# A change to a kernel

A Trainium2 kernel in Tile. Each change is traced through the code before it is run; then its result is given, and at the end why.

## The inputs

From the reference program:

~~~python
D_MODEL = 1024
BATCH = 1
SEQ = 256
DEPTH = 4
GRID_W = 64
CTX_LEN = 256
N_MIXERS = 3
ALPHA = (2 * DEPTH) ** 0.25
BETA = (8 * DEPTH) ** -0.25
LN_EPS = 1e-5
SCAN_BLOCK = 128
S5_GROUP = 16
S5_GROUPS = D_MODEL // S5_GROUP
S5_STATE = 64
ML_INNER = 2 * D_MODEL
ML_HEADS = 4
ML_HEAD_DIM = ML_INNER // ML_HEADS
ML_CONV = 3
CV_KERNEL = 31
FFN_HIDDEN = ((8 * D_MODEL // 3 + 255) // 256) * 256
FFN_CONV = 3
N_S5_LAYERS = (DEPTH + 2) // 3
N_ML_LAYERS = (DEPTH + 1) // 3
N_CV_LAYERS = DEPTH // 3
kernel_name = 'hybrid_s5_mlstm_conformer_prefix_trunk'
F32 = jnp.float32
~~~

The reference program's inputs, by name, type and shape:

~~~text
x: float32 [1, 256, 1024]
c: float32 [1, 1024]
ctx: float32 [1, 256, 1024]
c_ctx: float32 [1024]
mod_w: float32 [4, 1024, 6144]
mod_b: float32 [4, 6144]
post_ln_g: float32 [4, 2, 1024]
post_ln_b: float32 [4, 2, 1024]
ffn_w_gate: float32 [4, 1024, 2816]
ffn_w_up: float32 [4, 1024, 2816]
ffn_conv_w: float32 [4, 3, 3, 2816]
ffn_conv_b: float32 [4, 2816]
ffn_w_down: float32 [4, 2816, 1024]
s5_lambda_re: float32 [2, 2, 64, 64]
s5_lambda_im: float32 [2, 2, 64, 64]
s5_log_dt: float32 [2, 2, 64]
s5_b_re: float32 [2, 2, 64, 64, 16]
s5_b_im: float32 [2, 2, 64, 64, 16]
s5_c_re: float32 [2, 2, 64, 16, 64]
s5_c_im: float32 [2, 2, 64, 16, 64]
s5_d: float32 [2, 1024]
s5_w_glu: float32 [2, 1024, 2048]
s5_b_glu: float32 [2, 2048]
ml_w_up: float32 [1, 1024, 4096]
ml_conv_w: float32 [1, 3, 2048]
ml_conv_b: float32 [1, 2048]
ml_w_q: float32 [1, 2048, 2048]
ml_w_k: float32 [1, 2048, 2048]
ml_w_v: float32 [1, 2048, 2048]
ml_w_gates: float32 [1, 3, 2048, 16]
ml_b_gates: float32 [1, 16]
ml_gn_g: float32 [1, 2048]
ml_skip: float32 [1, 2048]
ml_w_down: float32 [1, 2048, 1024]
cv_w_in: float32 [1, 1024, 2048]
cv_b_in: float32 [1, 2048]
cv_dw_w: float32 [1, 31, 1024]
cv_dw_b: float32 [1, 1024]
cv_ln_g: float32 [1, 1024]
cv_ln_b: float32 [1, 1024]
cv_w_out: float32 [1, 1024, 1024]
cv_b_out: float32 [1, 1024]
~~~

## The kernel

This version passes the check below. Parts that the changes do not touch are left out, as marked.

~~~python
import math
from collections import deque
from contextlib import ExitStack
import numpy as np
import concourse.bass as bass
import concourse.tile as tile
from concourse import mybir
F32 = mybir.dt.float32
F32R = mybir.dt.float32r
AF = mybir.ActivationFunctionType
ALU = mybir.AluOpType
P = 128
D = 1024
DEPTH = 4
KD = D // P
FH = 2816
NF = FH // P
E = 2048
KE = E // P
NH = 4
HD = 512
G = 64
GS = 16
ALPHA = (2 * DEPTH) ** 0.25
EPS = 1e-5
NEG = -1e30
TWO_PI = 2.0 * math.pi
MAGIC = 12582912.0
# ... lines 29 to 31 left out
CTX, LAT = 0, 1
NB = 64 * 64
NH16 = 6
WHL = 5
W32 = 5
NF5 = 8
NKEEP = 3
PE_TAPS = (0, -2, 2, -4, 4, -6, 6)
POOL_TAPS = (-15, 15, -14, 14, -13, 13, -12, 12)
def rd(ap):
    return ap.bitcast(F32)
def view(ap, dims, off=0):
    return bass.AP(tensor=ap.tensor, offset=ap.offset + off, ap=[list(ap.ap[0])] + [list(d) for d in dims])
class Trunk:
    def __init__(self, ctx, tc, A, out):
        self.tc, self.nc, self.A, self.out = tc, tc.nc, A, out
        ep = lambda **k: ctx.enter_context(tc.tile_pool(**k))
# ... lines 49 to 57 left out
        c = self.cp.tile([P, 560], F32, name="consts")
        nc.sync.dma_start(c, A["consts"])
        self.ident = c[:, 0:128]
# ... lines 61 to 68 left out
        self.lncol = self.cp.tile([P, 2 * DEPTH, 2, KD], F32, name="lncol")
        nc.sync.dma_start(self.lncol, A["lncol"])
        self.mods = {}
        cc = self.cp.tile([P, KD, 2], F32, name="ccin")
        nc.sync.dma_start(cc, A["cc"])
        self.cs = self.cp.tile([P, KD, 32], F32, name="cs")
# ... lines 75 to 84 left out
    def fill(self, n=1):
        for _ in range(n):
            if self.fillers:
                self.fillers.popleft()()
    def drain(self):
        self.fill(len(self.fillers))
    def mm(self, name="mm"):
        return self.pm.tile([P, 512], F32, tag="mm", name=name)
    def acc(self, name="acc"):
        return self.pa.tile([P, 512], F32, tag="acc", name=name)
    def f5(self, name):
        return self.sp.tile([P, 512], F32, tag="f5", name=name, bufs=NF5)
    def slot(self, name, dt=F32):
        return self.hp.tile([P, 4096], dt, tag="h", name=name, bufs=NH16)
    def quarters(self, name, dt=F32R):
        st = {"n": 0}
        def get(_=None):
            i = st["n"] % 4
            if i == 0:
                st["t"] = self.slot(name, dt).rearrange("p (a n) -> p a n", a=4)
            st["n"] += 1
            q = st["t"][:, i]
            return q.rearrange("p (h n) -> p h n", h=2) if dt == F32R else q
        return get
    def zt(self, name):
        return self.zp.tile([P, D], F32, tag="z", name=name, bufs=4)
    def eng(self, n, rate_g=2.1, base_g=150.0, rate_v=1.04, base_v=70.0):
        v, g = self.load["V"] + n * rate_v + base_v, self.load["G"] + n * rate_g + base_g
        if v <= g:
            self.load["V"] = v
            return self.nc.vector
        self.load["G"] = g
        return self.nc.gpsimd
    def lo(self, out, src, hi, e=None):
        if e is None:
            e = self.lo_pat[self.lo_n % len(self.lo_pat)]
            self.lo_n += 1
        (self.nc.vector if e == "V" else self.nc.gpsimd).tensor_tensor(out=out, in0=src, in1=rd(hi), op=ALU.subtract)
    def split(self, src, hi, lo, e=None, he="A"):
        nc = self.nc
        if he == "A":
            nc.scalar.copy(hi, src)
        elif he == "V":
            nc.vector.tensor_copy(hi, src)
        else:
            nc.gpsimd.tensor_scalar(out=hi, in0=src, scalar1=1.0, scalar2=None, op0=ALU.mult)
        self.lo(lo, src, hi, e)
    def wraw(self, src, tag="w32", bufs=W32):
        w = self.wp.tile([P, 1024], F32, tag=tag, name=tag, bufs=bufs)
        dst = w if len(src.shape) == 2 else w.rearrange("p (k n) -> p k n", k=src.shape[1])
        self.last_w = self.nc.sync.dma_start(dst, src)
        return w
    def wload(self, src):
        w = self.wraw(src)
        hl = self.wp.tile([P, 2, 1024], F32R, tag="whl", name="whl", bufs=WHL)
        self.split(w, hl[:, 0], hl[:, 1])
        return hl
    def mm3(self, ps, wh, wl, xh, xl, first, last):
        mm = self.nc.tensor.matmul
        mm(ps, wh, xh, start=first, stop=False)
        mm(ps, wh, xl, start=False, stop=False)
        mm(ps, wl, xh, start=False, stop=last)
    def dense(self, outs, X, spans):
        for a, b in spans:
            for ps, hls in outs:
                nk = len(X)
                kc = nk // len(hls)
                for k in range(nk):
                    w = hls[k // kc].rearrange("p h (k n) -> p h k n", k=kc)[:, :, k % kc]
                    x = X[k]
                    self.mm3(ps[:, a:b], w[:, 0], w[:, 1], x[:, 0, a:b], x[:, 1, a:b], k == 0, k == nk - 1)
# ... lines 156 to 174 left out
        def mms(t):
            ts = slice(t * P, (t + 1) * P)
            res = []
            for half in range(2):
                ps = self.acc(f"tl{t}")
                for k in range(nk):
                    w = hls[k][:, :, half * 512:(half + 1) * 512]
                    self.mm3(ps, X[k][:, 0, ts], X[k][:, 1, ts], w[:, 0], w[:, 1], k == 0, k == nk - 1)
                res.append(ps)
            return res
        return self.close(tts, mms, lambda t, r: [emit(t, half, r[half]) for half in range(2)], end)
    def close(self, tts, mms, emit, end, X=None):
        R, z, hdst, nxt = end
        if nxt and X is None:
            X = nxt["begin"]()
        pend, outs = None, []
# ... lines 191 to 209 left out
    def mod_units(self, l, order=(1, 0, 2, 4, 3, 5), ring=("w32", W32), late=False):
        nc, A = self.nc, self.A
        st = {}
        def begin():
            col = self.cp.tile([P, 6, KD, 2], F32, tag="mcol", name=f"mcol{l}", bufs=2)
            self.mods[l] = (col, self.dp.tile([4, D], F32, name=f"grow{l}"))
        def unit(v, k):
            if k == 0:
                mb = self.sp.tile([P, 256], F32, tag="mb", name="mb", bufs=1)
                nc.sync.dma_start(mb, A["modb"][l, v])
                st[v] = (mb, self.mm(f"mod{v}"))
            mb, ps = st[v]
            w = self.wraw(A["modw"][l, k * P:(k + 1) * P, v * D:(v + 1) * D], *ring)
            for q in range(4):
                nc.tensor.matmul(ps[32 * q:32 * q + 32, 0:256], self.cs[:, k, :], w[:, q * 256:(q + 1) * 256],
                                 start=(k == 0), stop=(k == KD - 1), skip_group_check=True)
        def finish(v):
            mb, ps = st.pop(v)
            col, grow = self.mods[l]
            r = self.sp.tile([P, 256], F32, tag="mrow", name=f"mrow{v}", bufs=1)
# ... lines 230 to 245 left out
    def ucols(self, l, sub, fold):
# ... lines 247 to 251 left out
        ab = self.cp.tile([P, 2, KD, 2], F32, tag="ucol", name=f"ucol{l}{sub}", bufs=2)
# ... lines 253 to 258 left out
    def ut_pair(self, part, n, cols, X):
# ... lines 260 to 263 left out
        for k in range(KD):
# ... lines 265 to 267 left out
            u = self.sp.tile([P, 256], F32, tag="u2", name="u2", bufs=2)
# ... lines 269 to 277 left out
    def norm(self, dst, src, width, e="A"):
        nc = self.nc
        ns = (width + 511) // 512
        st = self.sp.tile([P, 2, 6], F32, tag="st", name="st", bufs=4)
        for i in range(ns):
            nc.vector.bn_stats(st[:, i, :], src[:, i * 512:(i + 1) * 512])
        mv = self.sp.tile([P, 4], F32, tag="mv", name="mv", bufs=4)
# ... lines 285 to 293 left out
    def rows(self, l, sub, tts):
# ... lines 295 to 297 left out
        R = {}
# ... lines 299 to 308 left out
    def resid(self, R, z, hsrc, t, half, ps, first, bias=None):
# ... lines 310 to 324 left out
    def post(self, R, z, t, dst):
        nc = self.nc
        if dst(t) is None:
            return
        e, q = (nc.vector, nc.sync) if self.final else (nc.gpsimd, nc.gpsimd)
        for half in range(2):
            hs = slice(half * 512, half * 512 + 512)
            hh = self.f5("hh")
            e.tensor_tensor(out=hh, in0=z[t][:, hs], in1=R["lng"][:, hs], op=ALU.mult)
            e.tensor_tensor(out=hh, in0=hh, in1=R["lnb"][:, hs], op=ALU.add)
            q.dma_start(dst(t)[:, hs], hh)
    def hdram(self, name):
        h = self.dp.tile([4, P, D], F32, name=name)
        return lambda t: h[t]
    def ffn(self, l, X, tts, hsrc, hdst, pool, nxt, mid=None):
        nc, A = self.nc, self.A
        lat = 0 not in tts
# ... lines 342 to 344 left out
        cw = self.sp.tile([P, NF, 10], F32, tag="cw", name="cw", bufs=1)
# ... lines 346 to 364 left out
        def part(f0, f1, first, ts=tts, hook=None):
            def emit(t, half, ps):
                self.resid(R, z, hsrc, t, half, ps, first)
            self.natural([hid[f] for f in range(f0, f1)],
                         lambda half, k: A["fdn"][l, half, f0 + k:f0 + k + 2].rearrange("k p n -> p k n"), ts, emit, hook)
        def end(ts, hook=None):
            part(12, 18, False, ts, hook)
            if hook:
                hook(8)
            return self.tail([hid[f] for f in range(18, 22)], lambda k: A["fdn"][l, :, 18 + k].rearrange("h p n -> p h n"), ts,
                             lambda t, half, ps: self.resid(R, z, hsrc, t, half, ps, False), (R, z, hdst, nxt))
        gu((0, 1), True)
        gu(range(2, 12))
        R = self.rows(l, 1, tts)
# ... lines 379 to 384 left out
        steps = deque(mid(z))
        def hook(n=2):
            for _ in range(min(n, len(steps))):
                steps.popleft()()
# ... lines 389 to 396 left out
        def tap(out, src, i):
            nc.vector.scalar_tensor_tensor(out=out, in0=src, scalar=w[:, i:i + 1], in1=out, op0=ALU.mult, op1=ALU.add)
# ... lines 399 to 415 left out
    def conformer(self, l, X, hsrc, hdst, pool, nxt):
        nc, A = self.nc, self.A
        V = nc.vector
        hact, dact, yact = self.quarters("hx"), self.quarters("dg"), self.quarters("cvy")
        cw = self.sp.tile([P, KD, 32], F32, tag="cw", name="cvw", bufs=1)
        nc.sync.dma_start(cw, A["cvdw"])
        cb = self.sp.tile([P, KD, 4], F32, tag="cb", name="cvb", bufs=1)
# ... lines 423 to 427 left out
        def span(o):
            return max(0, -o), 256 - max(0, o)
# ... lines 430 to 452 left out
            def prod(dst, o):
                a, b = span(o)
                nc.scalar.activation(s2(dst)[:, :, a:b], s2(hm)[:, :, a + o:b + o], AF.Copy, scale=cw[:, i, o + 15:o + 16])
# ... lines 456 to 491 left out
        Y = []
# ... lines 493 to 505 left out
    def finish(self, l, Y, src, tsrc, hsrc, hdst, nxt, bias=None):
        R = self.rows(l, 0, range(4))
        z = {t: self.zt(f"z{t}") for t in range(4)}
        self.natural(Y[:-4], src, range(4), lambda t, half, ps: self.resid(R, z, hsrc, t, half, ps, True, bias))
        X = self.tail(Y[-4:], tsrc, range(4), lambda t, half, ps: self.resid(R, z, hsrc, t, half, ps, False),
                      (R, z, hdst, nxt))
        return X, z
    def mlstm(self, l, X, hsrc, hdst, pool, nxt):
        nc, A = self.nc, self.A
        V = nc.vector
# ... lines 516 to 518 left out
        mc = self.sp.tile([P, KE, 6], F32, tag="cw", name="mlcol", bufs=1)
        nc.sync.dma_start(mc, A["mlcol"])
        bg = self.sp.tile([8, 2], F32, tag="bg", name="bg", bufs=1)
        nc.sync.dma_start(bg, A["mlbg"])
        dt = lambda n, *s: self.dp.tile([*s, P, 512], F32, name=n)
        xs, bs, vs, ss = dt("xs", KE), dt("bs", KE), dt("vs", NH, 4), dt("ss", NH, 4)
        us = self.dp.tile([KD, P, 2, 512], F32, name="us")
        for k in range(KD):
            nc.sync.dma_start(us[k], rd(X[k]))
        hc = self.sp.tile([P, KE, 2], F32, tag="hc", name="hc", bufs=1)
        V.tensor_scalar(out=hc, in0=mc[:, :, 4:6], scalar1=0.5, scalar2=None, op0=ALU.mult)
# ... lines 530 to 557 left out
        def gates(which, e, rhs_list, last):
            q = e % 4
            for j, r in enumerate(rhs_list):
                nc.tensor.matmul(gp[32 * q:32 * q + 16, :], wg[:, which, e, :], r, start=first[q],
                                 stop=last and j == len(rhs_list) - 1, skip_group_check=True)
                first[q] = False
# ... lines 564 to 639 left out
        def zunit(n=1):
            for _ in range(n):
                e = next(zn, None)
                if e is None:
                    return
                if not zst:
                    zst["t"] = self.slot("zz").rearrange("p (a n) -> p a n", a=8)
                pz = self.mm("pz")
                self.dense([(pz, [self.wload(A["mlup"][e, 1])])], X2, [(0, 512)])
                th = f5("th")
                nc.scalar.activation(th, pz, AF.Tanh, scale=0.5)
                V.scalar_tensor_tensor(out=zst["t"][:, e % 8], in0=th, scalar=1.0, in1=pz, op0=ALU.add, op1=ALU.mult)
        r8s = self.quarters("r8", F32)
        r8b = deque()
        def r8(name):
            if not r8b:
                q = r8s()
                r8b.extend([q[0:8, 0:512], q[0:8, 512:1024]])
            return r8b.popleft()
        gsb = f5("gsb")
        nc.gpsimd.memset(gsb, 0.0)
        for q in range(4):
            nc.scalar.copy(gsb[32 * q:32 * q + 16], gp[32 * q:32 * q + 16])
        gi, gf = r8("gi"), r8("gf")
        for fold, dst, j in ((self.foldi, gi, 0), (self.foldf, gf, 1)):
            ps = self.mm("gfold")
            nc.tensor.matmul(ps[0:8, :], fold, gsb, start=True, stop=True)
            V.tensor_scalar(out=dst, in0=ps[0:8, :], scalar1=bg[:, j:j + 1], scalar2=None, op0=ALU.add)
        zunit(pool["z0"])
        t1, t2, lf, Fc, g8, m8 = (r8(f"r{i}") for i in range(6))
        a8 = self.sp.tile([8, 512], F32, tag="a8", name="a8", bufs=1)
        V.tensor_scalar(out=t1, in0=gf, scalar1=-1.0, scalar2=None, op0=ALU.mult)
        V.tensor_tensor(out=t1, in0=t1, in1=gf, op=ALU.min)
        nc.scalar.activation(t2, t1, AF.Exp)
        nc.scalar.activation(t2, t2, AF.Ln, bias=1.0)
        V.tensor_scalar(out=t1, in0=gf, scalar1=0.0, scalar2=None, op0=ALU.min)
        V.tensor_tensor(out=lf, in0=t1, in1=t2, op=ALU.subtract)
        V.memset(t1, 1.0)
        def scan(out, d0, d1, init, op0, op1, bwd):
            if not bwd:
                V.tensor_tensor_scan(out=out, data0=d0, data1=d1, initial=init, op0=op0, op1=op1)
                return
            for a, b in ((0, 256), (256, 512)):
                ini = init if a == 0 else out[:, 0:1]
                rv = lambda x: view(x, [[-1, 256]], off=b - 1)
                V.tensor_tensor_scan(out=rv(out), data0=rv(d0), data1=rv(d1), initial=ini, op0=op0, op1=op1)
        Fb, gb = r8("Fb"), r8("gb")
        def both(dst, tmpb, d0, d1, init, op0, op1):
            scan(dst, d0, d1, init, op0, op1, False)
            scan(tmpb, d0, d1, init, op0, op1, True)
            V.tensor_scalar(out=dst, in0=dst, scalar1=self.dmask[:, 0:1], scalar2=None, op0=ALU.mult)
            V.scalar_tensor_tensor(out=dst, in0=tmpb, scalar=self.dmask[:, 1:2], in1=dst, op0=ALU.mult, op1=ALU.add)
        both(Fc, Fb, t1, lf, 0.0, ALU.mult, ALU.add)
        V.tensor_tensor(out=a8, in0=gi, in1=Fc, op=ALU.subtract)
        both(g8, gb, t1, a8, 0.0, ALU.mult, ALU.max)
        V.tensor_tensor(out=m8, in0=Fc, in1=g8, op=ALU.add)
        nc.scalar.activation(m8, m8, AF.Exp, scale=-1.0)
        V.tensor_scalar(out=g8, in0=g8, scalar1=-1.0, scalar2=None, op0=ALU.mult)
        gm = self.cp.tile([P, 4, 2, 8], F32, name="gm")
        ps = self.mm("gmt")
        for t in range(4):
            for j, src in enumerate((g8, m8)):
                o = (t * 2 + j) * 8
                nc.tensor.transpose(ps[:, o:o + 8], src[:, t * P:(t + 1) * P], self.ident[0:8, 0:8])
        V.tensor_copy(gm.rearrange("p a b c -> p (a b c)"), ps[:, 0:64])
        Y = []
        yact = self.quarters("Y")
        def stage_a(hd):
            ab = []
            for d in range(2):
                ps = self.mm("abc")
                nc.tensor.matmul(ps, view(self.ident[0:8], [[0, P]], off=d * 4 + hd), a8, start=True, stop=True)
                fd = zt2("fd")
                full, diag = fd[:, 0], fd[:, 1]
                nc.scalar.copy(full, ps)
                nc.gpsimd.tensor_tensor(out=diag.rearrange("p (b n) -> p b n", b=4),
                                        in0=full.rearrange("p (b n) -> p b n", b=4),
                                        in1=self.tri[d].unsqueeze(1).to_broadcast([P, 4, P]), op=ALU.add)
                ab.append((full, diag))
            VV = []
            for s in range(4):
                v = f5("vr")
                nc.sync.dma_start(v, vs[hd, s])
                if s % 2 == 0:
                    v2 = self.wp.tile([P, 2, 1024], F32R, tag="whl", name="V", bufs=WHL)
# ... lines 725 to 728 left out
        def stage_w(hd, t, ab):
# ... lines 730 to 732 left out
            den = self.sp.tile([P, 8], F32, tag="den", name="den", bufs=3)
            ws = []
            for d in range(2):
# ... lines 736 to 741 left out
                else:
                    rng = {0: [(128, 256)], 1: [], 2: [(0, 256), (384, 512)], 3: [(0, 256)]}[t]
                    lo, hi = {0: (0, 256), 1: (128, 256), 2: (0, 512), 3: (0, 512)}[t]
                    if t == 3:
                        nc.gpsimd.memset(w[:, 256:384], 0.0)
                for a, b in rng:
                    nc.scalar.activation(w[:, a:b], full[:, a:b], AF.Exp, bias=bias)
# ... lines 749 to 764 left out
        def stage_t(t, pw, pt):
            for s in range(2 if t < 2 else 4):
                nc.tensor.transpose(pt[s][:, t * P:(t + 1) * P], pw[:, s * P:(s + 1) * P], self.ident)
        def stage_p(pt):
            PT = []
            pact = self.quarters("PT")
            for s in range(4):
                a = 0 if s < 2 else 256
                x = pact()
                self.split(pt[s][:, a:], x[:, 0, a:], x[:, 1, a:], e="V")
                PT.append(x)
            return PT
        def stage_v(t, PT, VV):
            nb = 2 if t < 2 else 4
            ts = slice(t * P, (t + 1) * P)
            ps = self.mm("pv")
            for s in range(nb):
                self.mm3(ps, PT[s][:, 0, ts], PT[s][:, 1, ts], VV[s][:, 0], VV[s][:, 1], s == 0, s == nb - 1)
            n = f5("hn")
            self.norm(n, ps, 512)
            return n
        def stage_y(hd, hn):
            for e4 in range(4):
                e = hd * 4 + e4
                tp = self.mm("hnt")
                for t in range(4):
                    nc.tensor.transpose(tp[:, t * P:(t + 1) * P], hn[t][:, e4 * P:(e4 + 1) * P], self.ident)
                zb = zt2("zb")
                nc.sync.dma_start(zb[:, 1], bs[e])
                V.scalar_tensor_tensor(out=zb[:, 0], in0=tp, scalar=hc[:, e, 0:1], in1=zb[:, 1], op0=ALU.mult, op1=ALU.add)
                nc.gpsimd.tensor_tensor(out=zb[:, 0], in0=zb[:, 0], in1=zst["t"][:, e % 8], op=ALU.mult)
                x = yact()
                self.split(zb[:, 0], x[:, 0], x[:, 1], e="VG"[e4 % 2])
# ... lines 798 to 800 left out
        for hd in range(NH + 1):
# ... lines 802 to 814 left out
            if hd < NH:
                PT = stage_p(pt)
# ... lines 817 to 821 left out
    def s5_small(self, o, blk):
        nc, A = self.nc, self.A
        V = nc.vector
        S = [self.f5(f"s5s{i}").rearrange("p (a n) -> p a n", a=4) for i in range(3)]
# ... lines 826 to 828 left out
        crci = self.sp.tile([P, 2, 128], F32, tag="crci", name=f"crci{o}", bufs=1)
# ... lines 830 to 842 left out
        V.tensor_scalar(out=rr, in0=ang, scalar1=1.0 / TWO_PI, scalar2=MAGIC, op0=ALU.mult, op1=ALU.add)
# ... lines 844 to 846 left out
        V.tensor_scalar(out=ang, in0=ang, scalar1=math.pi, scalar2=-math.pi, op0=ALU.min, op1=ALU.max)
# ... lines 848 to 850 left out
        V.tensor_scalar(out=cs_, in0=cs_, scalar1=-2.0, scalar2=1.0, op0=ALU.mult, op1=ALU.add)
        PW = [blk(f"pw{d}").rearrange("p (k r g) -> p k r g", k=8, r=2) for d in range(2)]
# ... lines 853 to 885 left out
        a8 = self.cp.tile([P, 2, 2, 2, 32], F32, tag="s5a8", name=f"s5a8_{o}", bufs=1)
# ... lines 887 to 895 left out
    def s5_load(self, o, b, qb, qc):
        src = self.A["s5q"][o, b]
        if qc is None:
            self.nc.gpsimd.dma_start(qb, src)
            return qb[:, 0:512], qb[:, 512:1024]
        self.nc.sync.dma_start(qb, src[:, 0:512])
        self.nc.sync.dma_start(qc, src[:, 512:1024])
        return qb, qc
    def s5_sign(self, qb, qc, cz, e):
# ... lines 905 to 909 left out
        src = [qc[:, 0, d].rearrange("p (i j) s -> p i j s", j=2) for d in range(2)]
        if e is nc.gpsimd:
            for x in (qb[:, 1], qc[:, 0]):
                e.tensor_scalar(out=x, in0=x, scalar1=self.sgn, scalar2=None, op0=ALU.mult)
# ... lines 914 to 919 left out
        for d in range(2):
            nc.scalar.copy(dst[d], src[d])
    def s5_params(self, S, b, qb, qc, cz):
        nc = self.nc
        V = nc.vector
# ... lines 925 to 927 left out
        X = w4(self.f5("s5x"))
        tmp = w4(self.f5("s5xt"))
        bc = lambda x: view(x, [[64, 2], [1, 8], [0, GS]], off=8 * b)
        crb, cib = bc(S["cr"]), bc(S["ci"])
        for w, a, c, op in ((0, 0, 1, ALU.subtract), (1, 1, 0, ALU.add)):
# ... lines 933 to 936 left out
    def cmul(self, e, out, pw, ri_off, k0, st, b, X1, X2, n, j0, tmp):
        dims = lambda ri: view(pw, [[1, 8], [st * 128, n], [0, GS]], off=k0 * 128 + ri * 64 + 8 * b)
        xv = lambda x: x.unsqueeze(2).to_broadcast([P, 8, n, GS])
        ov = out.rearrange("p g (j s) -> p g j s", j=8)[:, :, j0:j0 + n]
        tv = tmp.rearrange("p (g j s) -> p g j s", g=8, j=8)[:, :, j0:j0 + n]
        e.tensor_tensor(out=ov, in0=dims(0), in1=xv(X1), op=ALU.mult)
        e.tensor_tensor(out=tv, in0=dims(1), in1=xv(X2), op=ALU.mult)
        e.tensor_tensor(out=ov, in0=ov, in1=tv, op=ALU.subtract)
    def s5_binc(self, S, d, b, X, out, tmp, e):
        out = out.rearrange("p (g n) -> p g n", g=8)
        k0, st, j0, jc = (6, -1, 0, 7) if d == 0 else (0, 1, 1, 0)
        self.cmul(e, out, S["PW"][d], 0, k0, st, b, X[:, 0, d], X[:, 1, d], 7, j0, tmp)
        ov = out.rearrange("p g (j s) -> p g j s", j=8)[:, :, jc]
        if e is self.nc.gpsimd:
            self.nc.scalar.copy(ov, X[:, 0, d])
        else:
            e.tensor_copy(ov, X[:, 0, d])
        return out
    def s5_g(self, S, d, b, qc, out, tmp, e, dgt):
        out = out.rearrange("p (g n) -> p g n", g=8)
        k0, st = (0, 1) if d == 0 else (7, -1)
        self.cmul(e, out, S["PW"][d], 0, k0, st, b, qc[:, 0, d], qc[:, 1, d], 8, 0, tmp)
        (self.nc.gpsimd if e is self.nc.gpsimd else self.nc.sync).dma_start(dgt[b, :, d].rearrange("p (g n) -> p g n", g=8), out)
    def s5_bt(self, Bp, bt):
        nc = self.nc
        for h in range(2):
            tp = self.pre("btp")
            for i in range(4):
                nc.tensor.transpose(tp[:, i * P:(i + 1) * P], Bp[:, h * 4 + i, :], self.ident)
            nc.scalar.copy(bt[:, h * 512:h * 512 + 512], tp)
    def s5_k(self, b, cz, Bp, dcol):
        nc = self.nc
        V = nc.vector
        kp = self.pre("khat")
        for d in range(2):
            for g2 in range(2):
                for i in range(4):
                    g = 2 * i + g2
                    nc.tensor.matmul(kp[32 * i:32 * i + 32, d * P:(d + 1) * P], cz[:, d, g, :], Bp[d][:, g, :],
                                     start=(g2 == 0), stop=(g2 == 1), skip_group_check=True)
        kc = self.f5("kc")
        nc.scalar.copy(kc[:, 0:128], kp[:, 0:128])
        V.scalar_tensor_tensor(out=kc[:, 112:128], in0=self.diag16, scalar=dcol[:, b:b + 1], in1=kc[:, 112:128],
                               op0=ALU.mult, op1=ALU.add)
        V.tensor_tensor(out=kc[:, 112:128], in0=kc[:, 112:128], in1=kp[:, 128:144], op=ALU.add)
        nc.scalar.copy(kc[:, 128:240], kp[:, 144:256])
        return kc
    def s5_m(self, kc, Mt):
        nc = self.nc
        Mt = Mt.rearrange("p (g n) -> p g n", g=8)
        for j4 in range(2):
            tp = self.mm("mtp")
            for jj in range(4):
                w0 = (7 - (j4 * 4 + jj)) * 16
                nc.tensor.transpose(tp[:, jj * P:(jj + 1) * P], kc[:, w0:w0 + 128], self.ident)
            nc.scalar.copy(view(Mt, [[16, 4], [128, 8], [1, 16]], off=j4 * 64),
                           tp.rearrange("p (j g s) -> p j g s", j=4, g=8))
        return Mt
    def s5_scol(self, cols):
        nc = self.nc
        res = []
        for v, cv in enumerate(cols):
            sc = self.cp.tile([P, 8, KD, 2], F32, tag=f"scol{v}", name=f"scol{v}", bufs=1)
            m = self.f5("scm")[:, 0:128].rearrange("p (g n) -> p g n", g=8)
            nc.vector.tensor_tensor(out=m, in0=cv.rearrange("p k r -> p (k r)").unsqueeze(1).to_broadcast([P, 8, 2 * KD]),
                                    in1=self.gmask.unsqueeze(2).to_broadcast([P, 8, 2 * KD]), op=ALU.mult)
            ps = self.mm("scp")
            nc.tensor.matmul(ps[:, 0:P], self.rep, m.rearrange("p g n -> p (g n)"), start=True, stop=True)
            nc.vector.tensor_copy(sc.rearrange("p g k r -> p (g k r)"), ps[:, 0:P])
            res.append(sc)
        return res
    def s5_u(self, part, v, U, scol):
        nc = self.nc
        r = 1 if part == CTX else 0
        for q in range(4):
            ps = self.acc("up")
            rows = slice(32 * q, 32 * q + 32)
            for g in range(16):
                nc.tensor.transpose(ps[:, g * 32:(g + 1) * 32], v[rows, g, :], self.ident[rows, rows])
            u = U[:, q * 16:(q + 1) * 16].rearrange("p (k g) c -> p k g c", k=2)
            p4 = ps.rearrange("p (k g c) -> p k g c", k=2, g=8)
            sv = lambda x: view(x, [[2, 2], [2 * KD, 8], [0, 32]], off=q * 4 + r)
            nc.vector.tensor_tensor(out=u, in0=p4, in1=sv(scol[0]), op=ALU.mult)
            (nc.gpsimd if q % 2 else nc.vector).tensor_tensor(out=u, in0=u, in1=sv(scol[1]), op=ALU.add)
    def s5_inc(self, part, b, U, bt, ST):
        nc = self.nc
        ps = self.mm("inc")
        for gi in range(8):
            a, e, g2 = gi // 4, (gi % 4) // 2, gi % 2
            for d in range(2):
                q = 2 * d + e
                ov = view(ps[32 * q:32 * q + 32], [[128, 2], [1, 64]], off=a * 256 + g2 * 64)
                nc.tensor.matmul(ov, U[:, 8 * b + gi, :], bt[:, d, gi * P:gi * P + P], start=True, stop=True, skip_group_check=True)
        i1 = self.f5("i1")
        nc.scalar.copy(i1, ps)
        return lambda: self.s5_inct(part, b, i1, ST)
    def s5_inct(self, part, b, i1, ST):
        nc = self.nc
        p2 = self.mm("inct")
        for a in range(2):
            for ri in range(2):
                nc.tensor.transpose(view(p2, [[128, 2], [1, 64]], off=ri * 256 + a * 64),
                                    i1[:, a * 256 + ri * 128:a * 256 + ri * 128 + 128], self.ident)
        moves = [(0, 0, ST[part], 1, 31), (1, 1, ST[part], 0, 31)]
        if part == CTX:
            moves += [(0, 31, ST[LAT], 0, 1), (1, 0, ST[LAT], 31, 1)]
        for d, c0, dst, slot, n in moves:
            off = d * 2048 + slot * 64 if dst.shape[1] == 4096 else d * 64
            nc.scalar.copy(view(dst, [[32, 2], [1, 4], [64, n]], off=off + 4 * b),
                           view(p2, [[256, 2], [32, 4], [1, n]], off=d * 128 + c0))
    def s5_mu(self, part, b, U, Mt, Y0):
        nc = self.nc
        ps = self.acc("mu")
        for a in range(2):
            for q in range(4):
                nc.tensor.matmul(ps[32 * q:32 * q + 32, a * P:(a + 1) * P], U[:, 8 * b + 4 * a + q, :], Mt[:, 4 * a + q, :],
                                 start=True, stop=True, skip_group_check=True)
        nc.scalar.copy(Y0[:, 2 * b:2 * b + 2].rearrange("p a n -> p (a n)"), ps[:, 0:256])
    def s5_scan(self, ST, a8, steps):
        V = self.nc.vector
        for k in steps:
            i, j = k % 32, (k + 1) % 32
            dp, dn = 2048 + (31 - 2 * i) * 64, 2048 + (31 - 2 * j) * 64
            prev, nxt = ST[k // 32], ST[(k + 1) // 32]
            cur = view(nxt, [[dn, 2], [32, 2], [1, 32]], off=j * 64)
            y1 = self.sp.tile([P, 2, 2, 32], F32, tag="sy1", name="sy1", bufs=2)
            y2 = self.sp.tile([P, 2, 2, 32], F32, tag="sy2", name="sy2", bufs=2)
            V.tensor_tensor(out=y1, in0=view(prev, [[dp, 2], [32, 2], [1, 32]], off=i * 64), in1=a8[:, 0], op=ALU.mult)
            V.tensor_tensor(out=y2, in0=view(prev, [[dp, 2], [-32, 2], [1, 32]], off=i * 64 + 32), in1=a8[:, 1], op=ALU.mult)
            V.tensor_tensor(out=y1, in0=y1, in1=cur, op=ALU.add)
            V.tensor_tensor(out=cur, in0=y1, in1=y2, op=ALU.add)
    def s5_st(self):
        ST = [self.slot(f"ST{i}") for i in range(2)]
        self.nc.vector.memset(ST[0][:, 0:64], 0.0)
        self.nc.vector.memset(ST[0][:, 2048 + 31 * 64:2048 + 32 * 64], 0.0)
        return ST
    def s5_sa(self, ST, part):
        nc = self.nc
        SA = self.slot("SA").rearrange("p (d n) -> p d n", d=2)
        for d in range(2):
            for hf in ((0, 1) if d == 0 else (1, 0)):
                for ri in range(2):
                    for g2 in range(2):
                        src = view(ST[part][64 * g2:64 * g2 + 64], [[64, 16], [1, 32]], off=d * 2048 + hf * 1024 + ri * 32)
                        dst = view(SA[64 * ri:64 * ri + 64, d], [[64, 16], [1, 32]], off=hf * 1024 + g2 * 32)
                        nc.scalar.copy(dst, src)
        return SA
    def s5_y(self, part, SA, Y0, dgt, Yx, colmajor, keep={}):
        nc = self.nc
        for ab in range(2):
            yg = self.zt("yg").rearrange("p (j a s) -> p j a s", j=8, a=8)
            for h in range(2):
                b0 = (ab * 2 + h) * 2
                gt = []
                for b in (b0, b0 + 1):
                    g = keep.get(b)
                    if g is None:
                        g = self.wp.tile([P, 2, 1024], F32, tag="whl", name="gt", bufs=WHL)
                        nc.sync.dma_start(g, dgt[b])
                    gt.append(g)
                ps = self.acc("y")
                nc.tensor.matmul(ps, self.ident, Y0[:, 2 * b0:2 * b0 + 4].rearrange("p a n -> p (a n)"),
                                 start=True, stop=False, skip_group_check=True)
                for a in range(4):
                    b, gi = b0 + a // 2, (a % 2) * 4
                    for d in range(2):
                        for q in range(4):
                            g = 8 * b + gi + q
                            lhs = view(SA[:, d], [[64, 32]], off=(g % 2) * 32 + g // 2)
                            nc.tensor.matmul(ps[32 * q:32 * q + 32, a * P:(a + 1) * P], lhs,
                                             gt[a // 2][:, d, (gi + q) * P:(gi + q + 1) * P],
                                             start=False, stop=(d == 1), skip_group_check=True)
                nc.scalar.activation(yg[:, :, 4 * h:4 * h + 4].rearrange("p j a s -> p a j s"),
                                     ps.rearrange("p (a j s) -> p a j s", a=4, j=8), AF.Gelu_apprx_tanh)
            for e in range(2):
                tp = self.mm("yt")
                for r in range(4):
                    nc.tensor.transpose(tp[:, r * P:(r + 1) * P], yg[:, e * 4 + r].rearrange("p a s -> p (a s)"), self.ident)
                src = view(tp, [[32, 4], [128, 4], [1, 32]])
                if colmajor:
# ... lines 1117 to 1120 left out
    def glu(self, l, o, Yx):
        nc, A = self.nc, self.A
        V = nc.vector
        X = [Yx[k // 4][:, k % 4] for k in range(KD)]
        row = self.quarters("rows", F32)
        g, bias = row("g"), row("bias")
        R = dict(gl=g, gc=g, lng=row("lng"), lnb=row("lnb"))
# ... lines 1128 to 1130 left out
        def part(tts, hsrc, z):
# ... lines 1132 to 1134 left out
            def emit(t, half, gate, ps):
                hs = slice(half * 512, half * 512 + 512)
                if gate:
                    sg[t] = self.f5("sg")
                    V.tensor_tensor(out=sg[t], in0=ps, in1=bias[:, 0:512], op=ALU.add)
                    nc.scalar.activation(sg[t], sg[t], AF.Sigmoid)
                    nc.gpsimd.tensor_tensor(out=sg[t], in0=sg[t], in1=g[:, hs], op=ALU.mult)
                    return
                hr = self.f5("hr")
# ... lines 1144 to 1148 left out
            def mms(acc, t, k, w):
                ts = slice(t * P, (t + 1) * P)
                self.mm3(acc, X[k][:, 0, ts], X[k][:, 1, ts], w[:, 0], w[:, 1], k == 0, k == KD - 1)
# ... lines 1152 to 1158 left out
                def chunk(k):
                    if k % 2 == 0:
                        hls[k] = self.wload(A["glu"][o, half, int(gate), k:k + 2].rearrange("k p n -> p k n"))
                    return hls[k - k % 2][:, :, (k % 2) * 512:(k % 2) * 512 + 512]
                def rest(t, ks, ws):
                    for k, w in zip(ks, ws):
                        mms(accs[t], t, k, w)
# ... lines 1166 to 1179 left out
    def s5_dcol(self, o):
        dcol = self.sp.tile([P, KD], F32, tag="dcol", name="dcol", bufs=1)
        self.nc.sync.dma_start(dcol, self.A["s5d"][o])
        return dcol
    def s5_first(self, hsrc, hdst, nxt):
        nc, A, tc = self.nc, self.A, self.tc
        self.pre = self.acc
        V = nc.vector
        zt = self.zt
        dgt = self.dp.tile([8, P, 2, 1024], F32, name="dgt0")
        ST = self.s5_st()
# ... lines 1191 to 1194 left out
        S = self.s5_small(0, lambda n: pw.popleft())
        dcol = self.s5_dcol(0)
        czs = [pB[:, 1024:1536], pB[:, 1536:2048]]
        qcs = [pB[:, 2048 + i * 512:2560 + i * 512] for i in range(4)]
        nc.gpsimd.memset(pB[:, 1024:2048], 0.0)
        R, Q = {}, {}
        def load(b):
            Q[b] = self.s5_load(0, b, self.f5("qb"), qcs[b % 2])
        def prep_v(b):
            self.s5_sign(*Q[b], czs[b % 2], V)
            qc, X, cz = self.s5_params(S, b, *Q[b], czs[b % 2])
            R[b] = cz, [self.s5_binc(S, d, b, X, zt("Bp"), tv, V) for d in range(2)]
        def prep_t(b):
            cz, Bp = R[b]
            bt = self.wp.tile([P, 2, 1024], F32, tag="whl", name="bt", bufs=WHL)
            for d in range(2):
                self.s5_bt(Bp[d], bt[:, d])
            R[b] = bt, self.s5_k(b, cz, Bp, dcol)
        keep = {}
        def gload(b):
            nc.gpsimd.dma_start(qcs[2 + b % 2], A["s5q"][0, b, :, 512:1024])
        def gmat(b):
            q = qcs[2 + b % 2]
            nc.gpsimd.tensor_scalar(out=q[:, 0:256], in0=q[:, 0:256], scalar1=self.sgn, scalar2=None, op0=ALU.mult)
            if b + 1 < 8:
                gload(b + 1)
            q = q.rearrange("p (w d g s) -> p w d g s", w=2, d=2, g=8)
            gk = None
            if b >= 8 - NKEEP:
                gk = keep[b] = self.wp.tile([P, 2, 1024], F32, tag="whl", name="gt", bufs=WHL)
            for d in range(2):
                self.s5_g(S, d, b, q, Gp if gk is None else gk[:, d], tg, nc.gpsimd, dgt)
        vs = []
        def vload(part):
            v = self.wp.tile([P, 2048], F32, tag="whl", name="v", bufs=WHL).rearrange("p (g n) -> p g n", g=16)
            nc.sync.dma_start(v, A["v0"][part])
            vs.append(v)
# ... lines 1232 to 1238 left out
        for i, u in enumerate(self.mod_units(0, (1, 0), late=True)):
            u()
            if i == 7:
                with tc.issue_after(self.last_w.ins):
                    vload(CTX)
        with tc.issue_after(self.last_w.ins):
            vload(LAT)
        scol = self.s5_scol(self.ucols(0, 0, None))
        prep_t(0)
        U2 = self.slot("U").rearrange("p (a g c) -> p a g c", a=2, g=G)
        U = [U2[:, 0], U2[:, 1]]
        Y0 = self.slot("Y0").rearrange("p (h a n) -> p h a n", h=2, a=16)
        for part in (CTX, LAT):
            self.s5_u(part, vs[part], U[part], scol)
        self.fillers.extend(self.mod_units(0, (2, 4, 3, 5))[1:])
        self.fillers.extend(self.mod_units(1))
        for b in range(8):
            bt, kc = R.pop(b)
            tr = [self.s5_inc(part, b, U[part], bt, ST) for part in (CTX, LAT)]
            Mt = self.s5_m(kc, self.wp.tile([P, 1024], F32, tag="w32", name="Mt", bufs=W32))
            for f in tr:
# ... lines 1260 to 1265 left out
            if b + 1 < 8:
                prep_t(b + 1)
            for part in (CTX, LAT):
                self.s5_mu(part, b, U[part], Mt, Y0[:, part])
            self.fill(self.nf0)
        self.pre = self.mm
        Yx = None
        R = part = None
        for p_ in (CTX, LAT):
            self.s5_scan(ST, S["a8"], range(0, 31) if p_ == CTX else range(31, 63))
            if p_ == CTX:
                self.fill(self.nf1)
            SA = self.s5_sa(ST, p_)
            if Yx is None:
                Yx = [self.slot(f"Yx{i}", F32R).rearrange("p (q h n) -> p q h n", q=4, h=2) for i in range(2)]
            self.s5_y(p_, SA, Y0[:, p_], dgt, Yx, False, keep if p_ == CTX else {})
            if p_ == CTX:
                R, part = self.glu(0, 0, Yx)
                self.lo_pat = "G"
# ... lines 1285 to 1294 left out
        X = nxt["begin"]()
        for ps in range(4):
            end = run(ps)
            self.fill(self.nf3)
            if ps == 1:
                nxt["pair"](CTX, zs, X)
            if ps == 2:
                for t in (0, 1):
                    self.post(R, zs, t, hdst)
        return self.close((2, 3), *end, (R, zs, hdst, nxt), X), zs
    def s5_prep_units(self, out):
        o = 1
        dp = lambda n, s: self.dp.tile(s, F32, name=n)
# ... lines 1308 to 1310 left out
        def small():
            pA, pB = self.slot("pA"), self.slot("pB")
            st["c"] = [cell(p, i) for p in (pA, pB) for i in range(4)]
            pw = deque(st["c"][0:2])
            st["S"] = self.s5_small(o, lambda n: pw.popleft())
            st["dcol"] = self.s5_dcol(o)
            out.update(S=st["S"], dbt=dbt, dgt=dgt, dmt=dmt)
        V, GP = self.nc.vector, self.nc.gpsimd
        def load(b):
            qb, qc = self.s5_load(o, b, self.zt("qbc"), None)
            cz = self.f5("s5cz")
            self.s5_sign(qb, qc, cz, GP)
            st[b] = qb, qc, cz
        def params(b):
            st["p"] = self.s5_params(st["S"], b, *st.pop(b))
        def binc(b, d):
            st[f"B{d}"] = self.s5_binc(st["S"], d, b, st["p"][1], st["c"][4 + d], st["c"][2], V)
        def bt(b, d):
            self.s5_bt(st[f"B{d}"], st["c"][6])
            self.nc.scalar.dma_start(dbt[b, :, d], st["c"][6])
        def m(b):
            self.s5_m(self.s5_k(b, st["p"][2], [st["B0"], st["B1"]], st["dcol"]), st["c"][7])
            self.nc.scalar.dma_start(dmt[b], st["c"][7])
        def g(b, d):
            self.s5_g(st["S"], d, b, st["p"][0], st["c"][3], self.zt("s5t"), GP, dgt)
        def both(*fs):
            def run():
                for f in fs:
                    f()
            return run
# ... lines 1341 to 1346 left out
        return u
    def s5_part(self, prep, part, z):
        nc, A = self.nc, self.A
        V = nc.vector
        if part == CTX:
            prep["ns"] = self.dp.tile([512, D], F32, name="ns")
            prep["U"] = self.slot("U").rearrange("p (a g c) -> p a g c", a=2, g=G)
            cy = self.sp.tile([P, 128], F32, tag="cy", name="cy", bufs=1)
            ST = prep["ST"] = [self.slot("ST0"), cy]
            V.memset(ST[0][:, 0:64], 0.0)
            V.memset(ST[0][:, 2048 + 31 * 64:2048 + 32 * 64], 0.0)
        else:
            ST = prep["ST"]
            cy, ST[LAT] = ST[LAT], self.slot("ST1")
            V.tensor_copy(ST[LAT][:, 0:64], cy[:, 0:64])
            V.tensor_copy(ST[LAT][:, 2048 + 31 * 64:2048 + 32 * 64], cy[:, 64:128])
        ns, U = prep["ns"], prep["U"][:, part]
        ring = lambda n: self.wp.tile([P, 2048], F32, tag="whl", name=n, bufs=WHL)
        def start():
            for t in (2 * part, 2 * part + 1):
                nc.sync.dma_start(ns[t * P:(t + 1) * P], z[t])
            if part == CTX:
                w = prep["U"][:, LAT].rearrange("p g c -> p (g c)").rearrange("p (j d) -> p j d", j=8)
                src = bass.AP(tensor=ns.tensor, offset=ns.offset, ap=[[256, 4], [8 * D, 32], [D, 8], [1, 256]])
                nc.sync.dma_start(w, src)
            else:
                w = ring("w").rearrange("p (j d) -> p j d", j=8)
                for e in range(2):
                    for q in range(4):
                        src = bass.AP(tensor=ns.tensor, offset=ns.offset + (256 + e) * D + 256 * q,
                                      ap=[[2 * D, 32], [64 * D, 4], [1, 256]])
                        nc.sync.dma_start(w[32 * q:32 * q + 32, 4 * e:4 * e + 4], src)
            v = ring("v").rearrange("p (g n) -> p g n", g=16)
            V.tensor_copy(v.rearrange("p g (j s) -> p j g s", j=8), w.rearrange("p j (g s) -> p j g s", s=GS))
            self.s5_u(part, v, U, prep["scol"])
        pend = deque()
        def inc(b):
            bt = self.wp.tile([P, 2, 1024], F32, tag="whl", name="bt", bufs=WHL)
            nc.sync.dma_start(bt, prep["dbt"][b])
            pend.append(self.s5_inc(part, b, U, bt, ST))
            if b:
                pend.popleft()()
        def scan():
            pend.popleft()()
            self.s5_scan(ST, prep["S"]["a8"], range(0, 31) if part == CTX else range(31, 63))
        return [start] + [lambda b=b: inc(b) for b in range(8)] + [scan]
    def s5_last(self, prep, z, hsrc, hdst, nxt, rest=()):
        nc = self.nc
        zt = self.zt
        c8 = lambda x: x.rearrange("p (g n) -> p g n", g=8)
        for f in self.s5_part(prep, LAT, z):
            f()
        ST, U2 = prep["ST"], prep["U"]
        for u in rest:
            u()
        Y0 = self.slot("Y0")[:, 0:2048].rearrange("p (a n) -> p a n", a=16)
        for b in range(8):
            mt = c8(zt("mt"))
            nc.sync.dma_start(mt, c8(prep["dmt"][b]))
            self.s5_mu(LAT, b, U2[:, LAT], mt, Y0)
        SA = self.s5_sa(ST, LAT)
        Yx = [self.slot(f"Yx{i}", F32R).rearrange("p (q h n) -> p q h n", q=4, h=2) for i in range(2)]
        self.s5_y(LAT, SA, Y0, prep["dgt"], Yx, True)
        R, part = self.glu(3, 1, Yx)
        zs = {t: self.zt(f"z{t}") for t in (2, 3)}
        run = part((2, 3), hsrc, zs)
        for ps in range(4):
            end = run(ps)
        return self.close((2, 3), *end, (R, zs, hdst, nxt)), zs
    def next_x(self, cols):
        def begin():
            x = self.quarters("X")
            return [x() for k in range(KD)]
        return dict(begin=begin, pair=lambda part, z, X: self.ut_pair(part, z, cols(), X))
    def input_h(self):
        A = self.A
        return lambda t: A["ctx"][t * P:(t + 1) * P] if t < 2 else A["x"][(t - 2) * P:(t - 1) * P]
    def run(self):
        tc = self.tc
        lat = (2, 3)
        out = lambda t: self.out[(t - 2) * P:(t - 1) * P]
        hs = [self.input_h()] + [self.hdram(f"h{i}") for i in range(7)] + [out]
        prep = {}
        pool = dict(fill=2, vf=(2, 0, 0, 0, 0, 0, 0, 0) + (2, 2, 2, 2) * 6, z0=4, a1=4, at=2, zt=((0, 1, 0, 1), (0, 1, 0, 1), (1, 1, 1, 1), (1, 1, 1, 1), (0, 0, 0, 0)))
        pool["vfill"] = lambda: self.s5_prep_units(prep)
        pool["afill"] = lambda: self.mod_units(2)
        nx = lambda l, sub, fold: self.next_x(lambda: self.ucols(l, sub, fold))
# ... lines 1434 to 1437 left out
        m3 = self.mod_units(3, (1, 0, 2, 4, 3, 5))
        m3.insert(19, lambda: prep.update(scol=self.s5_scol(self.ucols(3, 0, 5))))
        self.fillers.extend(m3[:29])
        X, z = self.conformer(2, X, hs[4], hs[5], pool, nx(2, 1, 4))
        h6 = lambda t: hs[6](t) if t >= 2 else None
        _, z = self.ffn(2, X, range(4), hs[5], h6, pool, None, lambda z: self.s5_part(prep, CTX, z))
        X, z = self.s5_last(prep, z, hs[6], hs[7], nx(3, 1, 6), m3[29:])
        self.lo_pat = "VG"
        self.final = True
        self.ffn(3, X, lat, hs[7], hs[8], pool, None)
def layout(I):
    f = lambda n: np.asarray(I[n])
    c = np.ascontiguousarray
    R = {}
    R["x"], R["ctx"] = f("x")[0], f("ctx")[0]
    tok = np.stack([R["ctx"], R["x"]], 0).reshape(2, 32, 8, 4, 16, GS)
    R["v0"] = c(tok.transpose(0, 3, 1, 4, 2, 5).reshape(2, P, 16, P))
    R["cc"] = c(np.stack([f("c")[0], f("c_ctx")]).reshape(2, KD, P).transpose(2, 1, 0))
# ... lines 1456 to 1469 left out
    R["s5dt"] = c(f("s5_log_dt").reshape(2, 128))
    br, bi = (f(n).reshape(2, 2, 8, 8, 64, GS).transpose(0, 2, 4, 1, 3, 5) for n in ("s5_b_re", "s5_b_im"))
    cr, ci = (f(n).reshape(2, 2, 8, 8, GS, 64).transpose(0, 2, 5, 1, 3, 4) for n in ("s5_c_re", "s5_c_im"))
    top, bot = np.stack([br, bi, cr, ci], 3), np.stack([bi, br, ci, cr], 3)
    R["s5q"] = c(np.concatenate([top, bot], 2).reshape(2, 8, P, 1024))
    R["s5d"] = c(f("s5_d").reshape(2, KD, P).transpose(0, 2, 1))
    glu = f("s5_w_glu").reshape(2, 2, 8, 4, GS, 2, 2, 512).transpose(0, 6, 5, 1, 3, 2, 4, 7)
    R["glu"] = c(glu.reshape(2, 2, 2, KD, P, 512))
    R["glub"] = c(f("s5_b_glu").reshape(2, 2, 2, 512).transpose(0, 2, 1, 3)[:, :, ::-1].reshape(2, 2, 1, D))
# ... lines 1479 to 1513 left out
def kernel(**inputs):
    import concourse.bacc as bacc
    from concourse.bass_utils import run_bass_kernel_spmd
    arrays = {f"in_{n}": np.ascontiguousarray(a) for n, a in layout(inputs).items()}
    nc = bacc.Bacc("TRN2", target_bir_lowering=False, num_devices=1)
    A = {n[3:]: nc.dram_tensor(n, a.shape, mybir.dt.from_np(a.dtype), kind="ExternalInput").ap() for n, a in arrays.items()}
    out = nc.dram_tensor("out", (256, D), F32, kind="ExternalOutput").ap()
    with tile.TileContext(nc, schedule_with_timeline_sim=True) as tc:
        with ExitStack() as ctx:
            Trunk(ctx, tc, A, out).run()
    r = run_bass_kernel_spmd(nc, [arrays], core_ids=[0])
    return np.asarray(r.results[0]["out"]).reshape(1, 256, D)
~~~

## The check

Each version is built for the chip and then run in the instruction-level simulator with its race detector on. The run must end, and the outputs must be finite and agree with the reference within bounds. A version can fail by a data race, a semaphore race, a deadlock, NaN or inf, wrong values, a read of memory that it has not written, or a refusal by the build. The simulator fills memory that was never written with NaN and refuses most reads of bytes that still belong to an earlier tile. Tile gives a tile its slot at its first write; tiles of one tag take their slots in the order in which the code first writes them, while other ready work may be reordered; a deadlock over slots is found when the kernel is built. The race detector takes semaphore waits and drains, with what follows from them, as order. Queue order serves between TensorE's matmuls and transposes, except in the row-tile case below; on another engine it does not order a compute instruction's write after an earlier compute instruction's read, whatever the distance. It also counts as data races, when nothing orders them, two engines on one PSUM bank and 32-partition quadrant, reads included; two matmuls from different row tiles of one tiling mode into one bank and quadrant; and two Pool instructions in which different Q7 cores both read or both write the same 16 partitions, the cores being counted from each operand's start partition. A wait on an engine's compute instruction covers its earlier compute instructions. Most reads of SBUF or PSUM bytes last written under another tensor's name are refused, padding included.

## Change 1, to the kernel above

~~~diff
--- before.py
+++ after.py
@@ -1012,7 +1012,7 @@
             ps = self.acc("up")
             rows = slice(32 * q, 32 * q + 32)
             for g in range(16):
-                nc.tensor.transpose(ps[:, g * 32:(g + 1) * 32], v[rows, g, :], self.ident[rows, rows])
+                nc.tensor.transpose(ps[:, g * 32:(g + 1) * 32], v[rows, g], self.ident[rows, rows])
             u = U[:, q * 16:(q + 1) * 16].rearrange("p (k g) c -> p k g c", k=2)
             p4 = ps.rearrange("p (k g c) -> p k g c", k=2, g=8)
             sv = lambda x: view(x, [[2, 2], [2 * KD, 8], [0, 32]], off=q * 4 + r)
@@ -1377,7 +1377,11 @@
                                       ap=[[2 * D, 32], [64 * D, 4], [1, 256]])
                         nc.sync.dma_start(w[32 * q:32 * q + 32, 4 * e:4 * e + 4], src)
             v = ring("v").rearrange("p (g n) -> p g n", g=16)
-            V.tensor_copy(v.rearrange("p g (j s) -> p j g s", j=8), w.rearrange("p j (g s) -> p j g s", s=GS))
+            vo, vi = v.rearrange("p g (j s) -> p j g s", j=8), w.rearrange("p j (g s) -> p j g s", s=GS)
+            if part == CTX:
+                nc.gpsimd.tensor_copy(vo, vi)
+            else:
+                nc.scalar.copy(vo, vi)
             self.s5_u(part, v, U, prep["scol"])
         pend = deque()
         def inc(b):
@@ -1389,12 +1393,19 @@
         def scan():
             pend.popleft()()
             self.s5_scan(ST, prep["S"]["a8"], range(0, 31) if part == CTX else range(31, 63))
-        return [start] + [lambda b=b: inc(b) for b in range(8)] + [scan]
+        steps = [start] + [lambda b=b: inc(b) for b in range(8)]
+        if part == CTX:
+            prep["scan"] = scan
+            return steps
+        return steps + [scan]
     def s5_last(self, prep, z, hsrc, hdst, nxt, rest=()):
         nc = self.nc
         zt = self.zt
         c8 = lambda x: x.rearrange("p (g n) -> p g n", g=8)
-        for f in self.s5_part(prep, LAT, z):
+        lat = self.s5_part(prep, LAT, z)
+        lat[0]()
+        prep["scan"]()
+        for f in lat[1:]:
             f()
         ST, U2 = prep["ST"], prep["U"]
         for u in rest:
~~~

### Trace

1. The diff, hunk by hunk.
 - `s5_u`: `v[rows, g, :]` becomes `v[rows, g]` in the transposes into the `acc` PSUM tile `up`.
 - `s5_part.start`: the regrouping copy from `w` to `v` (tag `whl`) moves from VectorE to GpSimd for CTX and to ScalarE for LAT. The views are unchanged.
 - `s5_part` return: CTX now returns 9 steps instead of 10 and stores its `scan` closure in `prep["scan"]`. LAT keeps 10.
 - `s5_last`: `s5_part(prep, LAT, z)` is called, then `lat[0]()`, then `prep["scan"]()`, then the other LAT steps. Touched are, among others, `pend`, the `f5` tile `i1`, the list `ST`, the tile `cy`, slots ST0 and ST1, and one `mm` PSUM tile.

2. `v[rows, g]`. `v` has shape [128, 16, 128]. Both spellings give [32, 128] at element offset g*128 within the partition row. For q=0, g=0 the columns are 0..127; for q=3, g=15 they are 1920..2047 on partitions 96..127. The operand is identical, so this hunk changes nothing.

3. The copy on GpSimd for CTX. Is either operand in PSUM? `w` is `prep["U"][:, LAT]`, half of an SBUF slot, and `v` is an SBUF `whl` tile of 2048 fp32. Both views have a partition dim plus j=8, g=16, s=16, and every partition step is dim 0. The count is 8*16*16 = 2048, so all of `v` is written before `s5_u` reads it on TensorE. Input and output both start at partition 0, so each Q7 core keeps to its own 16 partitions. The `w` bytes come from the DMA out of `ns` on `nc.sync`, written under the same tile; that cross-engine dependency gets its wait from Tile. This closes.

4. The copy on ScalarE for LAT. `w = ring("w")` is filled by eight DMAs: e=0,1 and q=0..3, each on partitions 32q..32q+31 and j = 4e..4e+3. Together they cover 128 partitions by 8 j. ScalarE reads and writes SBUF, and a plain fp32 copy is among its operations. The output again has 2048 elements per partition. Nothing is missing here.

5. Deferred scan, what it contains. `scan` does two things: `pend.popleft()()` and then `s5_scan(ST, ..., range(0, 31))`. The queue by hand for CTX:
 - `inc(0)` appends the closure of b=0, and `if b:` is false, so nothing is popped.
 - `inc(1)` appends b=1 and runs b=0.
 - `inc(4)` appends b=4 and runs b=3.
 - `inc(7)` appends b=7 and runs b=6. One entry, b=7, remains.
 The last `s5_inct(CTX, 7, i1, ST)` therefore runs only inside `scan`.

6. Does holding `i1` of b=7 starve tag `f5`? It takes one of NF5 = 8 slots until its transposes in `s5_last`. Seven remain for `resid`, `post` and the rest of the feed-forward, whose `hh` tiles die at their DMA. The bodies of `resid` and `close` are left out, so their peak is not counted. No printed line needs eight live `f5` tiles in that stretch, and no cycle is shown.

7. Does the deferred scan itself read the right state? For k=0: i=0, j=1, prev = ST[0], nxt = ST[0]. For k=30: i=30, j=31, and `ST[(k + 1) // 32]` is ST[0]. The CTX scan touches ST0 only. For d=0, LAT's first step k=31 reads slot 31 of ST[0] and adds into slot 0 of ST[1]. It still comes after the deferred scan in code order, since LAT's own scan is the last element of `lat[1:]`. That order closes.

8. What does the deferred b=7 `s5_inct` write? `moves` for CTX includes `(0, 31, ST[LAT], 0, 1), (1, 0, ST[LAT], 31, 1)`. At b=0..6 ST[LAT] is `cy`, with shape[1] = 128, so `off = d * 64`. The view `[[32, 2], [1, 4], [64, n]]` at `off + 4 * b` gives, for d=0:
 - b=0: columns 0..3 and 32..35.
 - b=3: columns 12..15 and 44..47.
 - b=6: columns 24..27 and 56..59.
 For d=1, 64 is added. Columns 28..31, 60..63, 92..95 and 124..127 belong to b=7.

9. Who writes those b=7 columns of `cy` before they are read? In the LAT branch of `s5_part`, at the call and not inside `start`, stand:
 `cy, ST[LAT] = ST[LAT], self.slot("ST1")`
 `V.tensor_copy(ST[LAT][:, 0:64], cy[:, 0:64])`
 `V.tensor_copy(ST[LAT][:, 2048 + 31 * 64:2048 + 32 * 64], cy[:, 64:128])`
 In `s5_last`, `lat = self.s5_part(prep, LAT, z)` precedes `prep["scan"]()`. These copies are therefore traced while b=7 is still pending. No memset touches `cy`; the two `V.memset` calls in the CTX branch go to `ST[0]`. The tag `cy` has bufs=1 and one printed tile. The 16 columns of b=7 have no writer before the copies, on any schedule, since nothing later in code order can supply them.

10. Does the late `s5_inct` write `cy` after all? `ST` is the same list object as `prep["ST"]`, so at that point ST[LAT] is ST1 with shape[1] = 4096. `off = d * 2048 + slot * 64`, giving for d=0 columns 28..31 and 60..63 of ST1, and for d=1 columns 2048 + 1984 + 28.. and + 60... These are the right places, and they overwrite what the copies put there. The final numbers could thus come out right, but the copies have already read the unwritten bytes. `cy` never receives its b=7 part.

11. Do the missing bytes hold older data? The pools are entered on one ExitStack, and `cy` has its own tag, so no earlier tile is shown there. The bytes are memory never written, filled with NaN. The DVE copy reads them and carries NaN into ST1 for a moment.

12. Weighing. The copy hunks and the index hunk close. Slot pressure from `i1` is only a possibility. The first certain fault is the VectorE copy of `cy[:, 0:64]`, which reads columns 28..31 and 60..63 before anything has written them. By cause this is a read of unwritten memory; the same event could be reported as NaN on the way, which ranks second. Wrong finite values are unlikely, because the later `s5_inct` repairs ST1. The forecast is a failure at that copy.

Verdict before the run: it reads memory that it has not written, or goes out of bounds (chance of passing: 4 in 100).

### Result

The version read memory that it had not written, or went out of bounds.

~~~text
RuntimeError: Attempt to read data for sbuf tensor cy_21852 (id: 2327) accessed memory that's partially uninitialized
~~~

## Trying a fix

Step 9 found it: `cy_21852` is the tile `cy`, whose b=7 columns are still unwritten when the LAT call copies it. A repair must run the pending `s5_inct` before that call; making it the tenth CTX step leaves only `s5_scan` deferred.

~~~diff
--- before.py
+++ after.py
@@ -1392,7 +1392,6 @@
                 pend.popleft()()
         def scan():
-            pend.popleft()()
             self.s5_scan(ST, prep["S"]["a8"], range(0, 31) if part == CTX else range(31, 63))
-        steps = [start] + [lambda b=b: inc(b) for b in range(8)]
+        steps = [start] + [lambda b=b: inc(b) for b in range(8)] + [lambda: pend.popleft()()]
         if part == CTX:
             prep["scan"] = scan
~~~

The eight CTX calls of `s5_inct` now fill all 128 columns of `cy` before the LAT copies read it. CTX returns ten steps, as before the change, so the hooks likely drain them all. `i1` no longer outlives the feed-forward. The deferred scan touches only ST0 and precedes the LAT scan. What remains is that the moved GpSimd and ScalarE copies now run to the end for the first time; steps 3 and 4 hold for them. Chance of passing: 89 in 100.

The patched version passed the check.

The pass confirms that `cy` is complete before the LAT copies read it; the patched version was not run on a chip. It cures the fault and gives up only the delay of the last context `s5_inct`. "for the first time" is false of the GpSimd copy: the writes of blocks 0 to 6 into `cy` depend on it, so it had finished in the failing run. That the hooks drain the steps rested on left-out lines. "must" is too strict: the switch of `ST[LAT]` and the two copies could instead be moved after the pending `s5_inct`.

## Why change 1 failed

The check refuses a VectorE copy's read of SBUF bytes that nothing has written, even where a later write would replace what was copied. Before the change, `pend.popleft()()` in the context `scan` ran inside one of the returned steps, so block 7's columns of `cy` were written before the LAT call's copies were traced.

On a chip (not run), by the code only the checker objects: `ST` is the same list, so the late `s5_inct` would write those same places of ST1, slots 0 and 31, before the scan step k=31 reads them.

The trace in hindsight. Step 9 decided it, resting on the recount in step 8: 4 blocks of 4 columns, 16 in all, with no writer before the copies. Step 10 rightly found that the late write lands in ST1.

Step 11 has a false statement: "carries NaN into ST1 for a moment"; the simulator refused the read itself, so nothing was carried.

Step 6 left the `f5` peak open because the bodies of `resid` and `close` are left out. The failing version reached the simulator, so its slots caused no deadlock found at build. The patched version keeps both moved copies and the index edit, which agrees with steps 2 to 4, though no run tested those hunks alone.

To carry over. When a deferred step also drains a queue of pending closures, list which bytes the last closure writes, and check that nothing traced between the old and new place, a call's set-up code included, reads or overwrites them.
